# A change to a kernel

A Trainium2 kernel in raw Bass. Each change is traced through the code before it is run; then its result is given, and at the end why.

## The inputs

From the reference program:

~~~python
D_MODEL = 1024
BATCH = 1
SEQ = 512
DEPTH = 1
D_A = 512
HEAD_DIM_A = 128
N_HEADS_A = D_A // HEAD_DIM_A
CHUNK_A = 64
N_HEADS_B = 8
HEAD_DIM_B = 64
D_B = N_HEADS_B * HEAD_DIM_B
IDX_HEADS = 8
IDX_DIM = 64
TOPK_MAX = 256
Q_BLOCK = 128
N_BUCKETS = 32
MAX_DISTANCE = 128
ALPHA = (2 * DEPTH) ** 0.25
BETA = (8 * DEPTH) ** -0.25
LN_EPS = 1e-5
RMS_EPS = 1e-6
SPLITS = [D_A, D_A, D_A, D_A, D_B, D_B, D_B, D_B, IDX_HEADS * IDX_DIM, IDX_DIM, IDX_HEADS, D_MODEL, D_MODEL]
N_IN = sum(SPLITS)
kernel_name = "hgrn2_dsa_gated_hybrid_deepnorm"
_drawn_inputs = setup_inputs
def setup_inputs(seed: int = 0) -> dict:
    key = jax.random.key(seed)
    ks = jax.random.split(key, 12)
    f32 = jnp.float32
    x = jax.random.normal(ks[0], (BATCH, SEQ, D_MODEL), f32)
    w_in = jax.random.normal(ks[1], (DEPTH, D_MODEL, N_IN), f32) * D_MODEL ** -0.5
    b_in = jax.random.normal(ks[2], (DEPTH, N_IN), f32) * 0.02
    w_up_a = jax.random.normal(ks[3], (DEPTH, D_A, D_MODEL), f32) * (D_A ** -0.5) * BETA
    w_up_b = jax.random.normal(ks[4], (DEPTH, D_B, D_MODEL), f32) * (D_B ** -0.5) * BETA
    w_out = jax.random.normal(ks[5], (DEPTH, D_MODEL, D_MODEL), f32) * (D_MODEL ** -0.5) * BETA
    lb_logits = jax.random.normal(ks[6], (DEPTH, D_A), f32) * 0.5
    norm_a_g = 1.0 + 0.02 * jax.random.normal(ks[7], (DEPTH, D_A), f32)
    rel_bias = jax.random.normal(ks[8], (N_BUCKETS, N_HEADS_B), f32) * 0.5
    ln_g = 1.0 + 0.02 * jax.random.normal(ks[9], (DEPTH, D_MODEL), f32)
    ln_b = 0.02 * jax.random.normal(ks[10], (DEPTH, D_MODEL), f32)
    return {"x": x, "w_in": w_in, "b_in": b_in, "w_up_a": w_up_a, "w_up_b": w_up_b, "w_out": w_out,
            "lb_logits": lb_logits, "norm_a_g": norm_a_g, "rel_bias": rel_bias, "ln_g": ln_g, "ln_b": ln_b}
def setup_inputs(seed=0):
    import zlib
    import numpy as np
    out = dict(_drawn_inputs(seed))
    spreads = {}
    factors = {'b_in': 8.0,
     'w_up_b': 2.876,
     'norm_a_g': 8.0,
     'rel_bias': 8.0,
     'ln_g': 2.845,
     'ln_b': 2.92}
    for name, (base, spread) in spreads.items():
        noise = np.random.default_rng([zlib.crc32(name.encode()), seed]).standard_normal(out[name].shape)
        drawn = base * np.exp(spread * noise) if base else spread * noise
        out[name] = __import__('jax').numpy.asarray(drawn.astype(out[name].dtype))
    for name, factor in factors.items():
        out[name] = (out[name] * factor).astype(out[name].dtype)
    return out
~~~

## The kernel

This version passes the check below. Parts that the changes do not touch are left out, as marked.

~~~python
from contextlib import ExitStack
import numpy as np
import concourse.bass as bass
from concourse import mybir
F32 = mybir.dt.float32
F32R = mybir.dt.float32r
I32 = mybir.dt.int32
ALU = mybir.AluOpType
ACT = mybir.ActivationFunctionType
P = 128
D_MODEL, SEQ, DEPTH = 1024, 512, 1
D_A = D_B = 512
HEADS_A, HEADS_B, HEADS_I = 4, 8, 8
# ... lines 14 to 17 left out
KT = D_MODEL // P
TB = SEQ // P
UW = 256
QSCALE = 64 ** -0.5
# ... lines 22 to 28 left out
UNITS = ["kiwi", "qi0", "qi1", "zb0", "zb1", "za0", "za1", "qb0", "kb0", "vb0", "qb1", "kb1", "vb1",
         "ia0", "ia1", "fa0", "fa1", "qa0", "qa1", "ga0", "ga1", "ga2", "ga3",
         "gb0", "gb1", "up0", "gb2", "up1", "gb3", "up2", "up3"]
NMAIN = len(UNITS)
# ... lines 33 to 36 left out
WKI = 64 + HEADS_I
NPROJ = [sum(n != "kiwi" and not n.startswith("up") for n in UNITS[:u]) for u in range(NMAIN + 1)]
# ... lines 39 to 45 left out
TREE = [("diag", 0), ("lv", 0), ("lv", 1), ("lv", 2), ("128", 0),
        ("lv", 3), ("256", 0), ("lv", 4), ("256", 1), ("lv", 5), ("lv", 6)]
NTREE = len(TREE)
Q_DOTS = 4 * 3
Q_ITEM = [39 + 2 * (i // 2) if i < 16 else 55 + 4 * ((i - 16) // 2) // 3 for i in range(len(ITEMS))]
Q_GROUP = [Q_ITEM[4 * n + 3] + 4 for n in range(len(GROUPS))]
Q_PREP = (64, 68)
Q_NEAR = (72, 78)
# ... lines 54 to 61 stand in the diff
    plan = {}
    for b, first, per in ((1, 18, 1.8), (2, 27, 1.8), (3, 36, 1.8)):
        for r in range(ROUNDS):
            plan.setdefault(first + int(r / per), []).append((b, r))
    return plan
def hybrid_kernel(nc, x_t, x_tok, w_units, w_kiwi, b_cols, b_ia, b_vb, lb_cols, g_cols, rel_bias,
                  ln_g, ln_b, one_hot, ident, causal, tree_masks, out):
    with ExitStack() as ctx:
        def sb(name, shape, dt=F32, stack=ctx):
            return stack.enter_context(nc.sbuf_tensor(name, shape, dt))
        def sem(name):
            return ctx.enter_context(nc.semaphore(name))
        sb("align", [P, (ALIGNED - DMA_SCRATCH - CONST_BYTES) // 4])
        x_hi, x_lo = (sb(n, [P, KT, SEQ], F32R) for n in ("x_hi", "x_lo"))
        w_raw = sb("w_raw", [P, 2, KT * UW])
        w_hi, w_lo = (sb(n, [P, 2, KT, UW], F32R) for n in ("w_hi", "w_lo"))
# ... lines 78 to 80 left out
        with ExitStack() as s:
# ... lines 82 to 86 left out
            wi_t = score[TB - 1][64:WKI, :]
            relus = sb("relus", [P, 2, SEQ], stack=s)
            v_b = sb("v_b", [P, TB, D_B], stack=s)
            with ExitStack() as s2:
                kiwi_raw = sb("kiwi_raw", [P, KT, WKI], stack=s2)
                kiwi_hi, kiwi_lo = (sb(n, [P, KT, WKI], F32R, s2) for n in ("kiwi_hi", "kiwi_lo"))
# ... lines 93 to 114 left out
        with ExitStack() as s:
            o_hi, o_lo = (sb(n, [P, 8, SEQ], F32R, s) for n in ("o_hi", "o_lo"))
            m_hi, m_lo = (sb(n, [P, KT, SEQ], F32R, s) for n in ("m_hi", "m_lo"))
            g_b = sb("g_b", [P, 4, SEQ], stack=s)
            mix = sb("mix", [P, 2, SEQ], stack=s)
        with ExitStack() as s:
            y_sb = sb("y_sb", [P, TB, D_MODEL], stack=s)
        sb("over", [P, U1 // 4])
        with ExitStack() as s:
            v_a = sb("v_a", [P, TB, D_A], stack=s)
            gate_a = sb("gate_a", [P, KT, SEQ], stack=s)
        with ExitStack() as s:
# ... lines 127 to 129 left out
            x_raw = sb("x_raw", [P, KT, SEQ], stack=s)
        with ExitStack() as s:
            ln_gb = sb("ln_gb", [P, 2, D_MODEL], stack=s)
# ... lines 133 to 137 left out
        ones_sb = sb("ones_sb", [P, P])
# ... lines 139 to 150 left out
        stats, aggr, rstd = sb("stats", [P, TB, 2, 6]), sb("aggr", [P, TB, 2]), sb("rstd", [P, TB, 2])
        ps = [ctx.enter_context(nc.psum_tensor(f"bank{i}", [P, 512], F32)) for i in range(8)]
        proj_bank, log_bank, turn_bank, out_bank = ps[0:2], ps[2:4], ps[4:6], ps[6:8]
        kiwi_bank = out_bank[0]
        up_bank = log_bank + turn_bank
        y_bank = [out_bank + proj_bank, log_bank + turn_bank]
# ... lines 157 to 163 stand in the diff
        consts_in, table_in, row_out, t5_in = sem("consts_in"), sem("table_in"), sem("row_out"), sem("t5_in")
        t5_done, logit_far = sem("t5_done"), sem("logit_far")
        ln_in = sem("ln_in")
        res_in = [sem(f"res_in{t}") for t in range(TB)]
        y_out = sem("y_out")
        table_full, table_done = sem("table_full"), sem("table_done")
        pool_set, bias_q_done = sem("pool_set"), sem("bias_q_done")
        lb_step, lb_exp, lb_log, dve_step = (sem(n) for n in ("lb_step", "lb_exp", "lb_log", "dve_step"))
        x_hi_done, x_lo_done = sem("x_hi_done"), sem("x_lo_done")
        hi_done, lo_done, lo_dve = sem("hi_done"), sem("lo_done"), sem("lo_dve")
        part_done = sem("part_done")
        proj_out = [sem(f"proj_out{j}") for j in range(2)]
        log_full, log_out = sem("log_full"), [sem(f"log_out{j}") for j in range(2)]
        turn_full, turn_out = sem("turn_full"), [sem(f"turn_out{j}") for j in range(2)]
        pv_done, recur_done = sem("pv_done"), sem("recur_done")
        out_out = [sem(f"out_out{j}") for j in range(2)]
        up_out = [sem(f"up_out{j}") for j in range(4)]
        w_idx_done, relu_used, pen_done = sem("w_idx_done"), sem("relu_used"), sem("pen_done")
        logit_pre, exp_done, rcp_done, norm_done = (sem(n) for n in ("logit_pre", "exp_done", "rcp_done", "norm_done"))
        z_sig, gate_a_done = sem("z_sig"), sem("gate_a_done")
        f_dve, f_act, cum_done, k_done = (sem(n) for n in ("forget_dve", "forget_act", "cum_done", "k_done"))
        seg_decay, rl_done, near_done = sem("seg_decay"), sem("rl_done"), sem("near_done")
        reset_set, far_done = sem("reset_set"), sem("far_done")
        dist_end, dist_done = sem("dist_end"), sem("dist_done")
        att_zero, att_done = sem("att_zero"), sem("att_done")
        fac_done, qk_done = sem("fac_done"), sem("qk_done")
        sq_done, rms_done, branch_a = (sem(n) for n in ("sq_done", "rms_done", "branch_a"))
        o_hi_done, o_lo_done = sem("o_hi_done"), sem("o_lo_done")
        mix_done, m_hi_done, m_lo_done = (sem(n) for n in ("mix_done", "m_hi_done", "m_lo_done"))
        y_full, y_aggr = sem("y_full"), sem("y_aggr")
        ln_log, ln_rstd, y_done = sem("ln_log"), sem("ln_rstd"), sem("y_done")
        rounds = topk_rounds()
        def unit_width(u):
            return WKI if u < NMAIN and UNITS[u] == "kiwi" else UW
        def raw(u):
            return kiwi_raw if u == 0 else w_raw[:, u % 2, :].rearrange("p (k n) -> p k n", k=KT)
        def split_target(u, kiwi, over_x, ring):
            if u == 0:
                return kiwi
            if NMAIN <= u < NMAIN + 2:
                c = (u - NMAIN) * UW
                return over_x[:, :, c:c + UW]
            return ring[:, u % 2, :, :]
        def wait_split_target(eng, u):
            gb3, up2, up3 = (UNITS.index(n) for n in ("gb3", "up2", "up3"))
            last = {NMAIN: gb3, NMAIN + 1: gb3, NMAIN + 2: up2, NMAIN + 3: up3}.get(u, u - 2)
            if last >= 1:
                eng.wait_ge(part_done, parts(last, 1))
# ... lines 212 to 221 stand in the diff
            eng.wait_ge(log_out[idx % 2], idx // 2 + 1)
        def wait_turn_out(eng, idx):
            eng.wait_ge(turn_out[idx % 2], idx // 2 + 1)
        def wait_tree_out(eng, p):
            wait_log_out(eng, TREE0 + NTREE * (p + 1) - 2)
            wait_log_out(eng, TREE0 + NTREE * (p + 1) - 1)
        def wait_lvl_multiplied(eng, p, lv):
            eng.wait_ge(log_full, TREE0 + NTREE * p + TREE.index(("lv", lv)) + 1)
# ... lines 230 to 233 left out
        def rows(h):
            return slice(64 * (h % 2), 64 * (h % 2) + 64)
        def queries(b):
            return slice(b * P, b * P + P)
        def tree_at(q):
            return [(p, n) for p in range(2) for n in range(NTREE) if Q_TREE[p] + TREE_AT[n] == q]
# ... lines 240 to 253 left out
        def wait_dist(eng, p, lv):
            eng.wait_ge(dist_done, 6 * p + lv)
# ... lines 256 to 263 left out
        def level_distance(engine, p, lv):
            h = LEVELS[lv]
            c = groups(flat(cum[:, 2 * p:2 * p + 2, :]), h)
            return engine.tensor_tensor(groups(dec[:, lv % 2, :], h), c,
                                        c[:, :, h - 1:h].broadcast_to([P, 2 * SEQ // (2 * h), 2 * h]), ALU.subtract)
        block = ctx.enter_context(nc.Block())
        @block.sync
        def _(sp):
            def load_half(u, a):
                c = slice(a * KT // 2 * UW, (a + 1) * KT // 2 * UW)
# ... lines 274 to 283 stand in the diff
                for a in range(2):
                    load_half(u, a)
                if u == 3:
                    sp.wait_ge(table_done, 1)
                    sp.dma_start(t5_row, table[:]).then_inc(row_out, 16)
                if u == 5:
                    sp.wait_ge(row_out, 16)
                    slid = bass.AP(t5_row.tensor, t5_row.offset, [[1, P], [T5W, HEADS_B], [1, 2 * P]])
                    sp.dma_start(t5_turned[:], slid).then_inc(t5_in, 16)
            sp.wait_ge(recur_done, HEADS_A)
            sp.dma_start(ln_gb[:, 0, :], ln_g.partition_broadcast(P)).then_inc(ln_in, 16)
            sp.dma_start(ln_gb[:, 1, :], ln_b.partition_broadcast(P)).then_inc(ln_in, 16)
            sp.wait_ge(mix_done, KT)
            for t in range(TB):
                sp.dma_start(x_res[:, t, :], x_tok[t]).then_inc(res_in[t], 16)
            for t in range(TB):
                for half in range(2):
                    c = slice(half * 512, half * 512 + 512)
                    sp.wait_ge(y_done, 2 * t + half + 1)
                    sp.dma_start(out[t][:, c], y_sb[:, t, c]).then_inc(y_out, 16)
            sp.wait_ge(y_out, 16 * 2 * TB)
        @block.tensor
        def _(pe):
            def split_product(dst, a_hi, a_lo, b_hi, b_lo, first, last):
                nc.tensor.matmul(dst, a_hi, b_hi, start=first, stop=False)
                nc.tensor.matmul(dst, a_hi, b_lo, start=False, stop=False)
                return nc.tensor.matmul(dst, a_lo, b_hi, start=False, stop=last)
# ... lines 311 to 318 stand in the diff
            def quarter_f(u, i, j):
                if j == 0:
                    wait_bank(u, i)
                c = slice(i * P, i * P + P)
                for k in range(4 * j, 4 * j + 4):
                    if i == 0:
                        wait_piece(u, k)
                    mm = split_product(proj_bank[i][:], w_hi[:, u % 2, k, c], w_lo[:, u % 2, k, c],
                                       x_hi[:, k, :], x_lo[:, k, :], k == 0, k == KT - 1)
                if j == 1:
# ... lines 329 to 347 stand in the diff
                    done = kiwi(k)
                    if k < KT - 1:
                        first_qi(0, k)
                done.then_inc(part_done, 1)
                first_qi(0, KT - 1).then_inc(part_done, 1)
                for k in range(KT // 2, KT):
                    done = first_qi(1, k)
                done.then_inc(part_done, 1)
            def quarter_t(u, i, j):
# ... lines 357 to 359 left out
                for k in range(KT):
                    if i == 0 and j == 0:
                        wait_piece(u, k)
                    mm = split_product(proj_bank[i][:, j * UW:(j + 1) * UW], x_hi[:, k, tk], x_lo[:, k, tk],
                                       w_hi[:, u % 2, k, :], w_lo[:, u % 2, k, :], k == 0, k == KT - 1)
                if j == 1:
                    mm.then_inc(part_done, 1)
            def turn_wi():
                pe.wait_ge(wi_done, 1)
                pe.wait_ge(early_in, 32)
                for t in range(TB):
                    mm = nc.tensor.transpose(turn_bank[0][:, t * HEADS_I:(t + 1) * HEADS_I], wi_t[:, queries(t)],
                                             id_sb[64:WKI, 64:WKI])
                mm.then_inc(wi_turned, 1)
            def quarter_up(u, i, j):
# ... lines 375 to 379 left out
                elif fill < 4:
# ... lines 381 to 383 left out
                c = slice(i * P, i * P + P)
                for k in range(4 * j, 4 * j + 4):
                    if i == 0:
                        wait_piece(u, k)
                    mm = split_product(up_bank[fill % 4][:], w_hi[:, u % 2, k, c], w_lo[:, u % 2, k, c],
# ... lines 389 to 395 left out
            def dots(i):
                b, h = DOTS[i]
                dst = log_slot(i)
# ... lines 399 to 407 left out
            def scores(i):
                b, h = ITEMS[i]
                dst = log_slot(QK0 + i)
# ... lines 411 to 442 left out
            def tree(p, n):
                kind, m = TREE[n]
                idx = TREE0 + NTREE * p + n
                dst = log_slot(idx)
# ... lines 447 to 486 left out
                else:
                    pe.wait_ge(far_done, 6 * p + 6)
                    for t in range(2):
                        mm = nc.tensor.matmul(dst[:, t * 256:t * 256 + 256], far[:, 2, m, queries(t)],
# ... lines 491 to 504 left out
            def mean_square(h):
# ... lines 506 to 508 left out
                nc.tensor.matmul(turn_bank[i % 2][:], ones_sb[:], square[:, h % 2, :], start=True,
                                 stop=True).then_inc(turn_full, 1)
            def side(q):
# ... lines 512 to 524 left out
                for h in range(HEADS_A):
                    if q == Q_TREE[h // 2] + 8:
                        recur(h)
                    if q == Q_TREE[h // 2] + 9:
                        mean_square(h)
            def t5_table():
                pe.wait_ge(table_in, 32)
# ... lines 532 to 537 stand in the diff
                    i, j = q // 2, q % 2
                    if name.startswith("up"):
                        quarter_up(u, i, j)
                    elif name[:2] in ("vb", "ia"):
                        quarter_t(u, i, j)
                    else:
                        quarter_f(u, i, j)
                    if (u, q) == (2, 1):
                        t5_table()
                        pe.wait_ge(pool_set, 1)
                    side(4 * u + q)
            for half in range(2):
                wait_lo(pe, NMAIN + 2 * half + 1, 4)
                for t in range(TB):
# ... lines 552 to 554 left out
                    elif half == 0:
                        pe.wait_ge(proj_out[t - 2], NPROJ[NMAIN])
                    else:
                        pe.wait_ge(up_out[t], 2 * KT // 4)
                    for k in range(KT):
                        if half == 0 and t == 0:
                            pe.wait_ge(m_lo_done, k + 1)
                        m = m_hi[:, k, queries(t)], m_lo[:, k, queries(t)]
                        if half == 0:
                            mm = split_product(bank[:], *m, x_hi[:, k, :], x_lo[:, k, :], k == 0, k == KT - 1)
                        else:
                            mm = split_product(bank[:].rearrange("p (s n) -> p s n", s=2), *m,
                                               w_hi[:, :, k, :], w_lo[:, :, k, :], k == 0, k == KT - 1)
# ... lines 568 to 584 stand in the diff
            def leave_bank(u, i):
                name = UNITS[u]
                kind = name[:2]
                if kind in ("vb", "ia", "up") or (name == "kiwi" and i == 1):
                    return
                act.wait_ge(part_done, parts(u, i))
                tile = 0 if name == "kiwi" else 2 * int(name[2]) + i
                c = 2 * u + i
                func, b_col, scale = ACT.Identity, bias[:, c:c + 1], 1.0
                if kind == "ki":
                    nc.scalar.activation(k_hi2[0:64, :], kiwi_bank[0:64, :], ACT.Identity,
                                         bias=bias[0:64, c:c + 1]).then_inc(k_hi_done, 1)
                    nc.scalar.activation(wi_t, kiwi_bank[64:WKI, :], ACT.Identity,
                                         bias=bias[64:WKI, c:c + 1]).then_inc(wi_done, 1)
                    return
                elif kind == "qi":
# ... lines 601 to 604 left out
                elif kind == "qb":
                    dst, b_col, scale = q_b[:, tile, :], bias_q[:, c:c + 1], QSCALE
                    act.wait_ge(bias_q_done, 1)
                elif kind == "kb":
                    dst = k_b[:, tile, :]
                elif kind in ("zb", "za"):
                    n = 2 * (u - UNITS.index("zb0")) + i
                    if n == 0:
                        act.wait_ge(x_lo_done, KT)
                    nc.scalar.activation(gate_a[:, n, :], proj_bank[i][:], ACT.Sigmoid, bias=b_col).then_inc(z_sig, 1)
                    return
                elif kind in ("fa", "qa"):
                    dst = (cum if kind == "fa" else q_a)[:, tile, :]
                    if name == "fa0" and i == 0:
                        act.wait_ge(pen_done, TB - 1)
                elif kind == "ga":
                    dst = gate_a[:, tile, :]
# ... lines 622 to 624 left out
                else:
                    dst, func = g_b[:, tile % 4, :], ACT.Sigmoid
# ... lines 627 to 630 left out
                nc.scalar.activation(dst, proj_bank[i][:], func, bias=b_col, scale=scale).then_inc(proj_out[i], 1)
# ... lines 632 to 677 left out
            def near_factors(p):
# ... lines 679 to 687 left out
                for dst, src in ((far_f[:, 0, :, 0:4:2], ends[:, :, 1:8:4]), (far_f[:, 1, :, 1:4:2], ends[:, :, 2:8:4]),
                                 (far_f[:, 2, :, 2:3], ends[:, :, 3:4]), (far_f[:, 3, :, 1:2], ends[:, :, 4:5])):
                    nc.scalar.activation(dst, src, ACT.Exp).then_inc(seg_decay, 1)
# ... lines 691 to 693 left out
            def level_factors(p, lv):
                wait_dist(act, p, lv)
                h = LEVELS[lv]
                v = groups(dec[:, lv % 2, :], h)
                nc.scalar.activation(v[:, :, h:2 * h], v[:, :, h:2 * h], ACT.Exp).then_inc(fac_done, 1)
                nc.scalar.activation(v[:, :, 0:h], v[:, :, 0:h], ACT.Exp, scale=-1.0).then_inc(fac_done, 1)
# ... lines 700 to 726 left out
            def expand(p):
# ... lines 728 to 732 left out
                for i in range(0, P, 32):
                    block = strided(att[i:i + 32, 0, 0, i:i + 32], [[TB * SEQ, 2], [SEQ + P, TB], [1, 32]])
                    nc.scalar.activation(block, att_d[i:i + 32], ACT.Copy).then_inc(att_done, 1)
# ... lines 736 to 740 left out
            def inverse_rms(h):
                i = len(ITEMS) + h
                act.wait_ge(turn_full, i + 1)
                nc.scalar.activation(square[:, h % 2, :], turn_bank[i % 2][:], ACT.Ln,
# ... lines 745 to 748 left out
            def round_merged(m):
                act.wait_ge(mix_done, m + 1)
                nc.scalar.activation(m_hi[:, m, :], mix[:, m % 2, :], ACT.Copy).then_inc(m_hi_done, 1)
            def side(q):
# ... lines 753 to 759 left out
                for p in range(2):
                    at = q - Q_PREP[p]
                    if at == 0:
                        forget(p, 0)
                        forget(p, 1)
                    if at == 1:
                        forget(p, 2)
                        forget(p, 3)
                    if at == 2:
                        forget(p, 4)
# ... lines 770 to 777 stand in the diff
                    if q == Q_TREE[p] + 7:
                        expand(p)
                for h in range(HEADS_A):
                    if q == Q_TREE[h // 2] + 8:
                        squares(h)
                    if q == Q_TREE[h // 2] + 9:
                        inverse_rms(h)
            nc.scalar.preload_act_table_set("sigmoid_and_others")
# ... lines 786 to 802 stand in the diff
            act.dma_start(hot_sb[:], one_hot).then_inc(table_in, 16)
            for dst, src in ((lb[:, 0, :], lb_cols), (g_a[:], g_cols), (causal_sb[:], causal), (masks_sb[:], tree_masks),
                             (bias_ia[:], b_ia.partition_broadcast(P)), (bias_vb[:], b_vb.partition_broadcast(P))):
                act.dma_start(dst, src).then_inc(consts_in, 16)
            act.wait_ge(pool_set, 1)
            act.wait_ge(early_in, 32)
            for q in range(4 * NMAIN):
# ... lines 810 to 812 left out
                elif j == 2 and u >= 1:
                    leave_bank(u, 0)
                elif q == 7:
                    leave_bank(0, 0)
                if u >= 2 and j < 2:
                    split_hi(u + 1 + (u == NMAIN - 1), j)
                elif u >= NMAIN - 2:
                    split_hi(u + 2 + (u == NMAIN - 1), j - 2)
# ... lines 821 to 824 left out
                if q == Q_MERGE:
                    nc.scalar.preload_act_table_set("sigmoid_and_others")
                side(q)
                if Q_MERGE <= q < Q_MERGE + 4:
                    j = q - Q_MERGE
                    act.wait_ge(branch_a, HEADS_A)
                    z = z_a if j < 2 else z_b
                    nc.scalar.activation(flat(o_hi[:, 2 * j:2 * j + 2, :]), flat(z[:, 2 * j % 4:2 * j % 4 + 2, :]),
                                         ACT.Copy).then_inc(o_hi_done, 1)
                if Q_MERGE + 4 <= q < Q_MERGE + 8:
                    j = q - Q_MERGE - 4
                    if q == Q_MERGE + 4:
# ... lines 837 to 847 left out
            for t in range(TB):
                act.wait_ge(y_aggr, t + 1)
                nc.scalar.activation(rstd[:, t, 0:1], aggr[:, t, 1:2], ACT.Ln, bias=eps[:, 1:2]).then_inc(ln_log, 1)
# ... lines 851 to 853 left out
        def _(dve):
            steps = [0]
            def link(ins):
                steps[0] += 1
                ins.then_inc(dve_step, 1)
                dve.wait_ge(dve_step, steps[0])
            def split_x(k):
                dve.wait_ge(x_hi_done, k + 1)
                nc.vector.tensor_tensor(x_lo[:, k, :], x_raw[:, k, :], x_hi[:, k, :].bitcast(F32),
                                        ALU.subtract).then_inc(x_lo_done, 1)
            def lower_bound():
                nc.vector.tensor_tensor(lb[:, 1, :], lb[:, 0, :], lb[:, 0, :], ALU.subtract).then_inc(lb_step, 1)
# ... lines 866 to 868 left out
                nc.vector.tensor_tensor(lb[:, 4, :], lb[:, 2, :], lb[:, 3, :], ALU.mult).then_inc(lb_step, 1)
                dve.wait_ge(lb_step, 3)
                nc.vector.tensor_tensor(lb[:, 5, :], lb[:, 4, :], lb[:, 4, :], ALU.subtract).then_inc(lb_step, 1)
# ... lines 872 to 876 left out
            def leave_bank(u, i):
                name = UNITS[u]
                kind = name[:2]
                if name == "kiwi" and i == 0:
                    dve.wait_ge(k_hi_done, 1)
                    dve.wait_ge(wi_done, 1)
                    nc.vector.scalar_tensor_tensor(out=k_lo2[0:64, :], in0=kiwi_bank[0:64, :],
                                                   scalar=bias[0:64, 2 * u:2 * u + 1], in1=k_hi2[0:64, :].bitcast(F32),
                                                   op0=ALU.add, op1=ALU.subtract).then_inc(kiwi_out, 1)
# ... lines 886 to 888 left out
                elif kind == "qi":
                    c = 2 * u + i
                    for h in (4 * int(name[2]) + 2 * i, 4 * int(name[2]) + 2 * i + 1):
                        dve.wait_ge(q_hi_done, h + 1)
                        ins = nc.vector.scalar_tensor_tensor(
# ... lines 894 to 906 left out
                elif kind in ("zb", "za"):
                    n = 2 * (u - UNITS.index("zb0")) + i
                    dve.wait_ge(z_sig, n + 1)
                    nc.vector.scalar_tensor_tensor(out=z_part(n), in0=proj_bank[i][:],
                                                   scalar=bias[:, 2 * u + i:2 * u + i + 1], in1=gate_a[:, n, :],
                                                   op0=ALU.add, op1=ALU.mult).then_inc(proj_out[i], 1)
            def scale_w():
                dve.wait_ge(wi_turned, 1)
                nc.vector.tensor_scalar(
                    w_idx[:], turn_bank[0][:, 0:TB * HEADS_I].rearrange("p (t h) -> p t h", t=TB),
                    WSCALE, None, ALU.mult).then_inc(w_idx_done, 1)
            def add_score(i):
# ... lines 919 to 927 left out
                else:
                    dve.wait_ge(relu_used, i)
                    ins = nc.vector.scalar_tensor_tensor(out=score[b][:], in0=relus[:, i % 2, 0:n], scalar=w,
# ... lines 931 to 936 left out
            def topk_round(b, r):
                link(nc.vector.max(best8[:], score[b][:]))
                link(nc.vector.match_replace(score[b][:], best8[:], score[b][:], TAKEN))
                if r == ROUNDS - 1:
                    nc.vector.tensor_scalar(pen[b][:], score[b][:], TAKEN, NEG, ALU.not_equal,
                                            ALU.mult).then_inc(pen_done, 1)
            def move_probs(i):
# ... lines 944 to 948 left out
                nc.vector.tensor_copy(prob_t[:, i % 4, 0:n], turn_bank[i % 2][:, 0:n]).then_inc(turn_out[i % 2], 1)
# ... lines 950 to 968 left out
            def gate_group(n):
# ... lines 970 to 976 left out
                nc.vector.tensor_tensor(z, out_bank[n % 2][:, 0:2 * P].rearrange("p (c t) -> p c t", c=2), z,
                                        ALU.mult).then_inc(out_out[n % 2], 1)
            def forget(p, n):
# ... lines 980 to 990 left out
                elif n == 1:
                    dve.wait_ge(f_act, 5 * p + 2)
                    nc.vector.scalar_tensor_tensor(out=log_sig, in0=f, scalar=0.0, in1=d[:, 0, :], op0=ALU.min,
                                                   op1=ALU.subtract).then_inc(f_dve, 1)
                    dve.wait_ge(f_dve, 4 * p + 3)
                    nc.vector.tensor_tensor(logs[:, 1, :], log_sig, f, ALU.subtract).then_inc(f_dve, 1)
                else:
# ... lines 998 to 1001 left out
                    for a in range(2):
                        nc.vector.tensor_tensor_scan(cum[:, 2 * p + a, :], reset[:], log_sig[:, a * SEQ:a * SEQ + SEQ],
                                                     0.0, ALU.mult, ALU.add).then_inc(cum_done, 1)
            def near_products(p):
# ... lines 1006 to 1009 left out
                nc.vector.tensor_tensor(q_r[:], q_r[:], q_a[:, 2 * p:2 * p + 2, :], ALU.mult).then_inc(near_done, 1)
                nc.vector.tensor_tensor(k_l[:], k_l[:], k_a[:, 2 * p:2 * p + 2, :], ALU.mult).then_inc(near_done, 1)
            def far_factors(p):
                dve.wait_ge(seg_decay, 5 * (p + 1))
                for dst, x, y in ((far_f[:, 2, :, 1:2], far_f[:, 2, :, 2:3], far_g[:, :, 2:3]),
                                  (far_f[:, 3, :, 2:3], far_f[:, 3, :, 1:2], far_g[:, :, 5:6]),
                                  (far_f[:, 2, :, 0:1], far_f[:, 2, :, 1:2], far_g[:, :, 1:2]),
                                  (far_f[:, 3, :, 3:4], far_f[:, 3, :, 2:3], far_g[:, :, 6:7])):
                    link(nc.vector.tensor_tensor(dst, x, y, ALU.mult))
            def far_products_128(p):
# ... lines 1020 to 1022 left out
                for kind, (src, quad0) in enumerate(((k_l, 0), (q_r, 2))):
                    for a in range(2):
                        s4 = src[:, a, :].rearrange("p (b s t) -> p b s t", b=2, t=SEG)[:, :, quad0:quad0 + 2, :]
                        f4 = far_f[:, kind, a, :].rearrange("p (b s) -> p b s", b=2)
                        nc.vector.tensor_tensor(far[:, kind, a, :].rearrange("p (b s t) -> p b s t", b=2, t=SEG), s4,
                                                f4.unsqueeze(3).broadcast_to([P, 2, 2, SEG]),
                                                ALU.mult).then_inc(far_done, 1)
            def far_products_256(p):
                for kind, (src, half) in enumerate(((k_l, 0), (q_r, 256)), 2):
                    s4 = src[:, :, half:half + 256].rearrange("p a (s t) -> p a s t", t=SEG)
                    nc.vector.tensor_tensor(far[:, kind, :, :].rearrange("p a (s t) -> p a s t", t=SEG), s4,
                                            far_f[:, kind, :, :].unsqueeze(3).broadcast_to([P, 2, 4, SEG]),
                                            ALU.mult).then_inc(far_done, 1)
            def end_distance(p):
                if p:
                    dve.wait_ge(far_done, 6)
                    wait_lvl_multiplied(dve, 0, 0)
                c = flat(cum[:, 2 * p:2 * p + 2, :]).rearrange("p (s t) -> p s t", t=SEG)
                dve.wait_ge(cum_done, 2 * (p + 1))
                nc.vector.tensor_tensor(flat(k_l[:]).rearrange("p (s t) -> p s t", t=SEG),
                                        c[:, :, SEG - 1:SEG].broadcast_to([P, 2 * NSEG, SEG]), c,
                                        ALU.subtract).then_inc(dist_end, 1)
            def distance(p, lv):
                if lv > 2:
                    dve.wait_ge(qk_done, 2 * (6 * p + lv - 2))
                level_distance(nc.vector, p, lv).then_inc(dist_done, 1)
            def level_products(p, lv):
                h = LEVELS[lv]
                ring = (lv - 1) % 2
                dve.wait_ge(fac_done, 2 * (6 * p + lv))
                if lv > 2:
                    wait_lvl_multiplied(dve, p, lv - 2)
                elif p:
                    wait_lvl_multiplied(dve, 0, lv + 4)
                v = groups(dec[:, lv % 2, :], h)
                q = groups(flat(q_a[:, 2 * p:2 * p + 2, :]), h)
                k = groups(flat(k_a[:, 2 * p:2 * p + 2, :]), h)
                nc.vector.tensor_tensor(flat(q_c[:, ring]).rearrange("p (n t) -> p n t", t=h), v[:, :, h:2 * h],
                                        q[:, :, h:2 * h], ALU.mult).then_inc(qk_done, 1)
                nc.vector.tensor_tensor(groups(k_c[:, ring, :], h)[:, :, 0:h], v[:, :, 0:h], k[:, :, 0:h],
                                        ALU.mult).then_inc(qk_done, 1)
            def tree_place(p, n):
                kind, m = TREE[n]
                if kind in ("128", "256") or (kind == "lv" and m < 2):
# ... lines 1067 to 1079 left out
                before = ("lv", m - 1) if m > 2 else ("diag", 0)
                wait_log_out(dve, TREE0 + NTREE * p + TREE.index(before))
# ... lines 1082 to 1085 left out
            def gate_branch_a(h):
                dve.wait_ge(rms_done, h + 1)
                for name in ("za0", "za1"):
                    wait_proj_out(dve, name, 0)
                    wait_proj_out(dve, name, 1)
                root = square[:, h % 2, :]
                nc.vector.tensor_tensor(root, out_bank[h % 2][:], root, ALU.mult).then_inc(out_out[h % 2], 1)
                dve.wait_ge(out_out[h % 2], len(GROUPS) // 2 + h // 2 + 1)
# ... lines 1094 to 1104 stand in the diff
                dve.wait_ge(o_hi_done, j + 1)
                nc.vector.tensor_tensor(flat(o_lo[:, 2 * j:2 * j + 2, :]), flat(z[:, 2 * j % 4:2 * j % 4 + 2, :]),
                                        flat(o_hi[:, 2 * j:2 * j + 2, :]).bitcast(F32),
                                        ALU.subtract).then_inc(o_lo_done, 1)
            def merge(m):
                u = UNITS.index(f"up{m // 2}")
# ... lines 1111 to 1118 left out
                nc.vector.tensor_tensor(mx, up_bank[fa][:], gate_a[:, m, :], ALU.mult).then_inc(up_out[fa], 1)
                nc.vector.tensor_tensor(gb, up_bank[fb][:], gb, ALU.mult).then_inc(up_out[fb], 1)
# ... lines 1121 to 1124 left out
                nc.vector.tensor_tensor(m_lo[:, m, :], mx, m_hi[:, m, :].bitcast(F32),
                                        ALU.subtract).then_inc(m_lo_done, 1)
            def residual(t, half):
                c = slice(half * 512, half * 512 + 512)
                dve.wait_ge(y_full, TB * half + t + 1)
                dve.wait_ge(res_in[t], 16)
                link(nc.vector.scalar_tensor_tensor(out=y_sb[:, t, c], in0=x_res[:, t, c], scalar=ALPHA,
                                                    in1=y_bank[half][t][:], op0=ALU.mult, op1=ALU.add))
                link(nc.vector.bn_stats(stats[:, t, half, :], y_sb[:, t, c]))
            def side(q):
# ... lines 1135 to 1151 left out
                    topk_round(b, r)
                for i in items_at(q)[::2]:
                    invert_sums(i)
                if u and u + 1 in LO_DVE:
                    for piece in ((), (0,), (1, 2), (3,))[j]:
                        split_lo(u + 1, piece)
# ... lines 1158 to 1174 stand in the diff
                        distance(p, at + 3)
                for p, n in tree_at(q):
                    tree_place(p, n)
# ... lines 1178 to 1184 stand in the diff
                    if at == 3:
                        far_products_256(p)
                for h in range(HEADS_A):
                    if q == Q_TREE[h // 2] + 9:
                        gate_branch_a(h)
                if Q_MERGE <= q < Q_MERGE + 4:
                    split_branches(q - Q_MERGE)
# ... lines 1192 to 1213 stand in the diff
                side(q)
                if q == Q_ITEM[0] - 3:
                    lower_bound()
                if q == 8:
                    scale_w()
                if q == 10:
                    dve.wait_ge(table_full, 1)
                    nc.vector.tensor_copy(table[:], turn_bank[0][0:HEADS_B, 0:T5W]).then_inc(table_done, 1)
                if q in (Q_ITEM[0] - 8, Q_ITEM[0] - 6):
                    turn_t5(0 if q == Q_ITEM[0] - 8 else 4)
            merge(KT - 1)
            for t in range(TB):
                residual(t, 0)
            for t in range(TB):
                residual(t, 1)
# ... lines 1229 to 1239 stand in the diff
        def _(pool):
            nc.gpsimd.memset(ones_sb[:], 1.0 / P)
# ... lines 1242 to 1248 stand in the diff
                                        ALU.subtract).then_inc(lo_done, 1)
            def bias_and_penalty(i):
                b, h = ITEMS[i]
                if i == 0:
                    pool.wait_ge(consts_in, 16 * N_CONSTS)
                if h % 4 == 0:
# ... lines 1255 to 1278 left out
            def side(q):
                j = q % 4
                u = q // 4 + 1
                if u >= 2 and u not in LO_DVE:
                    for piece in ((0,), (1, 2), (3,), ())[j]:
                        split_lo(u, piece)
# ... lines 1285 to 1313 left out
def kernel(**inputs):
# ... lines 1315 to 1317 left out
    x, w_in, b_in = a["x"][0], a["w_in"][0], a["b_in"][0]
# ... lines 1319 to 1354 left out
~~~

## The check

Each version is built for the chip and then run in the instruction-level simulator with its race detector on. The run must end, and the outputs must be finite and agree with the reference within bounds. A version can fail by a data race, a semaphore race, a deadlock, NaN or inf, wrong values, a read of memory that it has not written, or a refusal by the build. The simulator fills memory that was never written with NaN and refuses most reads of bytes that still belong to an earlier tile. The race detector takes semaphore waits and drains, with what follows from them, as order. Queue order serves between TensorE's matmuls and transposes, except in the row-tile case below; on another engine it does not order a compute instruction's write after an earlier compute instruction's read, whatever the distance. It also counts as data races, when nothing orders them, two engines on one PSUM bank and 32-partition quadrant, reads included; two matmuls from different row tiles of one tiling mode into one bank and quadrant; and two Pool instructions in which different Q7 cores both read or both write the same 16 partitions, the cores being counted from each operand's start partition. A wait on an engine's compute instruction covers its earlier compute instructions. Most reads of SBUF or PSUM bytes last written under another tensor's name are refused, padding included.

## Change 1, to the kernel above

~~~diff
--- before.py
+++ after.py
@@ -54,8 +54,10 @@
 Q_TREE = (73, 82)
 TREE_AT = (0, 1, 1, 2, 3, 3, 4, 4, 5, 5, 6)
 Q_MERGE = Q_TREE[1] + 10
-LO_DVE = (0, 1) + tuple(range(Q_PREP[0] // 4 + 1, Q_MERGE // 4 + 2))
+LO_DVE = tuple(range(Q_PREP[0] // 4 + 1, Q_MERGE // 4 + 2))
 ROUNDS = TOPK // 8
+FIRST_BEHIND = (0, 2, 4, 6)
+WARM = 10
 DMA_SCRATCH, CONST_BYTES, ALIGNED = 4096, 128, 6144
 FAR_COPIES = [sum(b >= 2 and h % 4 < 2 for b, h in ITEMS[:i + 1]) for i in range(len(ITEMS))]
 def topk_rounds():
@@ -157,7 +159,10 @@
         t5_row = nc.dram_tensor("t5_row", [HEADS_B, T5W], F32).ap()
         x_in = [sem(f"x_in{k}") for k in range(KT)]
         w_in = [[sem(f"w_in{j}_{a}") for a in range(2)] for j in range(2)]
+        first_in = [sem(f"first_in{j}") for j in range(KT // 2)]
         early_in = sem("early_in")
+        kiwi_hi_done, kiwi_lo_done, first_hi_done, first_lo_done = (
+            sem(n) for n in ("kiwi_hi_done", "kiwi_lo_done", "first_hi_done", "first_lo_done"))
         k_hi_done, q_hi_done, wi_done, kiwi_out, k_twice = (
             sem(n) for n in ("k_hi_done", "q_hi_done", "wi_done", "kiwi_out", "k_twice"))
         kiwi_in, wi_turned = sem("kiwi_in"), sem("wi_turned")
@@ -212,10 +217,19 @@
         def parts(u, i):
             return 2 * u + i if u else 1
         def wait_lo(eng, u, n):
-            if u in LO_DVE:
+            if u < 2:
+                eng.wait_ge((kiwi_lo_done, first_lo_done)[u], n)
+            elif u in LO_DVE:
                 eng.wait_ge(lo_dve, 4 * LO_DVE.index(u) + n)
             else:
-                eng.wait_ge(lo_done, 4 * (u - sum(d < u for d in LO_DVE)) + n)
+                eng.wait_ge(lo_done, 4 * (u - 2 - sum(d < u for d in LO_DVE)) + n)
+        def wait_hi(eng, u, j):
+            if u == 0:
+                eng.wait_ge(kiwi_hi_done, j // 2 + 1)
+            elif u == 1:
+                eng.wait_ge(first_hi_done, j + 1)
+            else:
+                eng.wait_ge(hi_done, 2 * (u - 2) + j // 2 + 1)
         def wait_proj_out(eng, name, i):
             eng.wait_ge(proj_out[i], NPROJ[UNITS.index(name)] + 1)
         def wait_log_out(eng, idx):
@@ -274,10 +288,10 @@
                 sp.dma_start(w_raw[:, u % 2, c], w_units[u - 1][:, c]).then_inc(w_in[u % 2][a], 16)
             for k in range(KT):
                 sp.dma_start(x_raw[:, k, :], x_t[:, k, :]).then_inc(x_in[k], 16)
-                if k == 1:
-                    load_half(1, 0)
-                if k == 4:
-                    load_half(1, 1)
+                if k in FIRST_BEHIND:
+                    j = FIRST_BEHIND.index(k)
+                    c = slice(2 * j * UW, 2 * j * UW + 2 * UW)
+                    sp.dma_start(w_raw[:, 1, c], w_units[0][:, c]).then_inc(first_in[j], 16)
             for u in range(2, NU):
                 if u >= 3:
                     wait_lo(sp, u - 2, 4)
@@ -311,8 +325,6 @@
             def wait_piece(u, k):
                 if k % 2 == 0:
                     wait_lo(pe, u, k // 2 + 1)
-                if u == 0:
-                    pe.wait_ge(x_lo_done, k + 1)
             def wait_bank(u, i):
                 if NPROJ[u]:
                     pe.wait_ge(proj_out[i], NPROJ[u])
@@ -329,19 +341,20 @@
                     mm.then_inc(part_done, 1)
             def opening():
                 def kiwi(k):
+                    dst, first, last = kiwi_bank[0:WKI, :], k == 0, k == KT - 1
                     wait_piece(0, k)
-                    return split_product(kiwi_bank[0:WKI, :], kiwi_hi[:, k, :], kiwi_lo[:, k, :],
-                                         x_hi[:, k, :], x_lo[:, k, :], k == 0, k == KT - 1)
+                    pe.wait_ge(x_hi_done, k + 1)
+                    nc.tensor.matmul(dst, kiwi_hi[:, k, :], x_hi[:, k, :], start=first, stop=False)
+                    nc.tensor.matmul(dst, kiwi_lo[:, k, :], x_hi[:, k, :], start=False, stop=False)
+                    pe.wait_ge(x_lo_done, k + 1)
+                    return nc.tensor.matmul(dst, kiwi_hi[:, k, :], x_lo[:, k, :], start=False, stop=last)
                 def first_qi(i, k):
                     wait_piece(1, k)
                     c = slice(i * P, i * P + P)
                     return split_product(proj_bank[i][:], w_hi[:, 1, k, c], w_lo[:, 1, k, c],
                                          x_hi[:, k, :], x_lo[:, k, :], k == 0, k == KT - 1)
-                for k in range(3):
+                for k in range(KT // 2):
                     kiwi(k)
-                for k in range(KT // 2):
-                    if k == 2:
-                        kiwi(3)
                     first_qi(0, k)
                     first_qi(1, k)
                 for k in range(KT // 2, KT):
@@ -532,6 +545,9 @@
                 pe.wait_ge(w_idx_done, 1)
                 nc.tensor.matmul(turn_bank[0][0:HEADS_B, 0:T5W], rel_sb[:], hot_sb[:], start=True,
                                  stop=True).then_inc(table_full, 1)
+            pe.wait_ge(pool_set, 1)
+            for n in range(WARM):
+                nc.tensor.matmul(turn_bank[1][:, 0:P], ones_sb[:], ones_sb[:], start=True, stop=True)
             opening()
             for u, name in list(enumerate(UNITS))[2:]:
                 for q in range(4):
@@ -568,17 +584,17 @@
                     mm.then_inc(y_full, 1)
         @block.scalar
         def _(act):
-            def round_tiles(u, k):
+            def round_tiles(u, k, done):
                 nc.scalar.activation(split_target(u, kiwi_hi, x_hi, w_hi)[:, k, :], raw(u)[:, k, :],
-                                     ACT.Copy).then_inc(hi_done, 1)
+                                     ACT.Copy).then_inc(done, 1)
+            def split_first(j):
+                act.wait_ge(first_in[j], 16)
+                round_tiles(1, slice(2 * j, 2 * j + 2), first_hi_done)
             def split_hi(u, a):
-                if u == 0:
-                    act.wait_ge(kiwi_in, 16)
-                else:
-                    act.wait_ge(w_in[u % 2][a], 16 * (u // 2 + u % 2))
+                act.wait_ge(w_in[u % 2][a], 16 * (u // 2))
                 if a == 0:
                     wait_split_target(act, u)
-                round_tiles(u, slice(4 * a, 4 * a + 4))
+                round_tiles(u, slice(4 * a, 4 * a + 4), hi_done)
             def round_x(k):
                 act.wait_ge(x_in[k], 16)
                 nc.scalar.activation(x_hi[:, k, :], x_raw[:, k, :], ACT.Copy).then_inc(x_hi_done, 1)
@@ -770,8 +786,9 @@
                     if q == Q_NEAR[p] - 1:
                         near_factors(p)
                 for p in range(2):
-                    for lv in range(max(1, q - Q_TREE[p] + 2), min(6, q - Q_TREE[p] + 2) + 1):
-                        level_factors(p, lv)
+                    for lv in range(1, 7):
+                        if q == Q_TREE[p] + (-1, -1, 1, 2, 3, 4)[lv - 1]:
+                            level_factors(p, lv)
                 for p, n in tree_at(q):
                     tree_copy(p, n)
                 for p in range(2):
@@ -786,17 +803,14 @@
             act.dma_start(kiwi_raw[:].rearrange("p k n -> p (k n)"), w_kiwi).then_inc(kiwi_in, 16)
             act.dma_start(bias[:], b_cols).then_inc(early_in, 16)
             act.dma_start(id_sb[:], ident).then_inc(early_in, 16)
-            split_hi(0, 0)
-            round_x(0)
-            split_hi(0, 1)
-            round_x(1)
-            round_x(2)
-            split_hi(1, 0)
-            round_x(3)
-            round_x(4)
-            split_hi(1, 1)
-            for k in range(5, KT):
+            act.wait_ge(kiwi_in, 16)
+            round_tiles(0, slice(0, 4), kiwi_hi_done)
+            for k in range(KT):
                 round_x(k)
+                if k in FIRST_BEHIND:
+                    split_first(FIRST_BEHIND.index(k))
+                if k == 2:
+                    round_tiles(0, slice(4, 8), kiwi_hi_done)
             split_hi(2, 0)
             split_hi(2, 1)
             act.dma_start(rel_sb[:], rel_bias).then_inc(table_in, 16)
@@ -1094,11 +1108,12 @@
                 nc.vector.scalar_tensor_tensor(out=z_a[:, h, :], in0=root, scalar=g_a[:, h:h + 1], in1=z_a[:, h, :],
                                                op0=ALU.mult, op1=ALU.mult).then_inc(branch_a, 1)
             def split_lo(u, j):
-                dve.wait_ge(hi_done, 2 * u + j // 2 + 1)
+                wait_hi(dve, u, j)
                 k = slice(2 * j, 2 * j + 2)
+                done = (kiwi_lo_done, first_lo_done)[u] if u < 2 else lo_dve
                 nc.vector.tensor_tensor(split_target(u, kiwi_lo, x_lo, w_lo)[:, k, :], raw(u)[:, k, :],
                                         split_target(u, kiwi_hi, x_hi, w_hi)[:, k, :].bitcast(F32),
-                                        ALU.subtract).then_inc(lo_dve, 1)
+                                        ALU.subtract).then_inc(done, 1)
             def split_branches(j):
                 z = z_a if j < 2 else z_b
                 dve.wait_ge(branch_a, HEADS_A)
@@ -1158,17 +1173,17 @@
                 for p in range(2):
                     if q in (Q_PREP[p], Q_PREP[p] + 1, Q_PREP[p] + 2):
                         forget(p, q - Q_PREP[p])
-                    if q == Q_NEAR[p] - 1:
+                    if q == Q_NEAR[p] - (2, 1)[p]:
                         end_distance(p)
+                    if q == Q_TREE[p] - (2, 1)[p]:
+                        distance(p, 1)
+                        distance(p, 2)
                     if q == Q_NEAR[p]:
                         near_products(p)
-                    if q == Q_NEAR[p] + 1:
-                        far_factors(p)
                 for p in range(2):
                     at = q - Q_TREE[p]
-                    if at == -1:
-                        distance(p, 1)
-                        distance(p, 2)
+                    if at == 0:
+                        level_products(p, 1)
                     if 1 <= at <= 5:
                         level_products(p, at + 1)
                     if 1 <= at <= 3:
@@ -1178,7 +1193,7 @@
                 for p in range(2):
                     at = q - Q_TREE[p]
                     if at == 0:
-                        level_products(p, 1)
+                        far_factors(p)
                         distance(p, 3)
                     if at == 2:
                         far_products_128(p)
@@ -1192,22 +1207,11 @@
                 m = merged_at(q)
                 if m is not None:
                     merge(m)
-            split_lo(0, 0)
-            split_x(0)
-            split_lo(0, 1)
-            split_x(1)
-            split_lo(0, 2)
-            split_lo(0, 3)
-            split_x(2)
-            split_lo(1, 0)
-            split_x(3)
-            split_lo(1, 1)
-            split_x(4)
-            split_lo(1, 2)
-            split_x(5)
-            split_x(6)
-            split_lo(1, 3)
-            split_x(7)
+            for j in range(KT // 2):
+                split_lo(0, j)
+                split_x(2 * j)
+                split_lo(1, j)
+                split_x(2 * j + 1)
             dve.wait_ge(early_in, 32)
             nc.vector.tensor_scalar(bias_q[:], bias[:], QSCALE, None, ALU.mult).then_inc(bias_q_done, 1)
             for q in range(4 * NMAIN):
@@ -1229,11 +1233,16 @@
                 if t == 0:
                     dve.wait_ge(ln_in, 32)
                 nc.vector.bn_aggr(aggr[:, t, :], stats[:, t, :, :].rearrange("p a b -> p (a b)")).then_inc(y_aggr, 1)
+                dve.wait_ge(y_aggr, t + 1)
+                halves = slice(0, 512), slice(512, 1024)
+                for c in halves:
+                    y = y_sb[:, t, c]
+                    centred = nc.vector.scalar_tensor_tensor(out=y, in0=y, scalar=aggr[:, t, 0:1], in1=ln_gb[:, 0, c],
+                                                             op0=ALU.subtract, op1=ALU.mult)
+                link(centred)
                 dve.wait_ge(ln_rstd, t + 1)
-                for c in (slice(0, 512), slice(512, 1024)):
+                for c in halves:
                     y = y_sb[:, t, c]
-                    link(nc.vector.scalar_tensor_tensor(out=y, in0=y, scalar=aggr[:, t, 0:1], in1=ln_gb[:, 0, c],
-                                                        op0=ALU.subtract, op1=ALU.mult))
                     nc.vector.scalar_tensor_tensor(out=y, in0=y, scalar=rstd[:, t, 1:2], in1=ln_gb[:, 1, c],
                                                    op0=ALU.mult, op1=ALU.add).then_inc(y_done, 1)
         @block.gpsimd
@@ -1242,7 +1251,7 @@
             nc.gpsimd.memset(eps[:, 0:1], RMS_EPS)
             nc.gpsimd.memset(eps[:, 1:2], LN_EPS).then_inc(pool_set, 1)
             def split_lo(u, j):
-                pool.wait_ge(hi_done, 2 * u + j // 2 + 1)
+                wait_hi(pool, u, j)
                 k = slice(2 * j, 2 * j + 2)
                 nc.gpsimd.tensor_tensor(split_target(u, kiwi_lo, x_lo, w_lo)[:, k, :], raw(u)[:, k, :],
                                         split_target(u, kiwi_hi, x_hi, w_hi)[:, k, :].bitcast(F32),
~~~

### Trace

1. Hunks in order.
- Constants: `LO_DVE` loses 0 and 1; `FIRST_BEHIND` and `WARM` are new.
- Semaphores: `first_in[0..3]`, `kiwi_hi_done`, `kiwi_lo_done`, `first_hi_done`, `first_lo_done`.
- `wait_lo` re-indexed; `wait_hi` new.
- SP: unit 1 arrives in four pieces in `w_raw[:, 1]`.
- PE: `wait_piece` loses its `x_lo_done` wait; `opening` is reordered; ten warm matmuls write `turn_bank[1]` (ps[5]).
- ACT: `round_tiles` takes a semaphore; `split_first`, `split_hi` and the opening order change; level 2 factors move to offset -1.
- DVE: `split_lo` picks its semaphore; `end_distance`, `distance`, `far_factors` and `level_products(p, 1)` move; the opening becomes a loop; the layer-norm tail centres before `ln_rstd`.
- Pool: `split_lo` uses `wait_hi`.

2. Unit 1 loading. Piece j covers columns 2·j·256 to 2·j·256+512, which are k tiles 2j and 2j+1 of `raw(1)`. `split_first(j)` waits `first_in[j]` at 16 and rounds `slice(2j, 2j+2)`. Each semaphore has one DMA, so no increments mix. SP issues the pieces after x tiles 0, 2, 4, 6, and ACT consumes them after the same k. All four pieces are written before they are read.

3. Does `w_in` still count right? Unit 1 no longer increments `w_in[1]`. Unit 2 needs 16·1 on `w_in[0]`, unit 3 needs 16·1 on `w_in[1]` (its first DMA), unit 4 needs 32, unit 5 needs 32. `16 * (u // 2)` matches each. SP reloads slot 1 for u=3 after `wait_lo(sp, 1, 4)`, which is `first_lo_done` ≥ 4. DVE reached that after `first_hi_done`, which ACT gave after `first_in`; both readers and the old DMA writes are covered.

4. `hi_done` now starts at unit 2: two increments per unit, so unit 2 piece 0 waits 1, unit 2 piece 3 waits 2, unit 3 piece 0 waits 3. `wait_hi` gives `2 * (u - 2) + j // 2 + 1`, the same numbers. `lo_done` was `u` minus the DVE units below it, including 0 and 1; it is now `u - 2` minus the rest, unchanged. `lo_dve` counts only the late units, and the index shrank by two with the removed producers. Printed users agree.

5. Opening loops, hunting a cycle. ACT: kiwi 0..3, x0, piece 0, x1, x2, piece 1, kiwi 4..7, x3, x4, piece 2, x5, x6, piece 3, x7. DVE: kiwi_lo 0, x_lo 0, first_lo 0, x_lo 1; then kiwi_lo 1 and on. For j=2 `wait_hi(dve, 0, 2)` wants `kiwi_hi_done` 2, issued after piece 1, with nothing in ACT's list waiting on DVE. PE at k=0 wants `kiwi_lo_done` 1, `x_hi_done` 1, `x_lo_done` 1, `first_lo_done` 1; at k=7 it wants `x_lo_done` 8, and pieces 4 were taken at k=6. All counts are reached: 4, 4, 8, 8, 2, 4. No cycle.

6. The removed wait was `if u == 0: pe.wait_ge(x_lo_done, k + 1)`. Is x_lo read earlier than it is ready? `kiwi(k)` now waits it before the third matmul, and `first_qi(i, k)` always follows `kiwi(k)`: for k<4 in the same trip, for 4..6 likewise, k=7 after the loop, and the last `first_qi(1, k)` loop after that. Closed. The kiwi group opens with `start=first` in ps[6], the others in ps[0] and ps[1]. The Trainium skill's PSUM page says a first matmul clears bits over its own bank and quadrants, so the three open groups do not clear each other. `part_done` still reads 1, 2, 3 in `parts` order.

7. Warm matmuls. `ones_sb` is memset on Pool and `pool_set` is on a later Pool memset; a wait covers the earlier one. The operands are fp32 [128,128], output 128 columns of ps[5], legal. Could another engine touch ps[5] then? Any reader of `turn_bank[1]` needs a PE result made later in PE's queue, so its wait covers these matmuls. They use the full array, start and stop set, leaving no group open. `turn_full` is not incremented.

8. Level factors. The old range gave lv 1 at offset -1, lv 2 at 0, lv 3 at 1, up to lv 6 at 4. The tuple moves only lv 2, to -1. `fac_done` order stays 1..6, then p=1. `wait_dist` asks 6p+2, given by `distance(p, 2)` at DVE q=71 (p=0) or 81 (p=1), no later than ACT's 72 and 81.

9. DVE around p=0. `end_distance(0)` goes to q=70, after `forget(0, 2)` at 66; it waits `cum_done` ≥ 2. `distance(0, 1)` and `(0, 2)` go to 71 and read the same `cum`, covered by that wait. `near_factors(0)` on ACT at 71 finds `dist_end`. Is `k_l` or `dec` still scratch at 70 or 71? `forget(1, 2)` also runs at 70, after `end_distance(0)` in the loop, and uses names `d` and `logs` whose bindings are left out, as are the placements of `k_l` and `dec`. That cannot be settled from the printed lines.

10. p=1: `far_factors(1)` moved from 79 to 82, so its `link` waits no longer precede `distance(1, 1)` at 81, which overwrites `dec`. Who orders the DVE reads of `dec` by `level_products(0, 5)` and `(0, 6)` at 77 and 78? PE's tree step for lv 6 must consume `qk_done`, and `tree_place(0, 10)` at 79 on DVE takes that PSUM result. Its precise `log_full` wait is left out, but the product it places depends on those reads. ACT's use of `dec` was before `fac_done` 12, already waited. Closed to that extent.

11. `level_products(p, 1)` now precedes `far_factors` and `tree_place`. It waits `fac_done` 2 or 14; that implies `distance(p, 1)` and all earlier DVE work. For p=1 `wait_lvl_multiplied(dve, 0, 5)` frees ring 0. `distance(p, 3)` still follows it and waits `qk_done` ≥ 2(6p+1). `far_factors` keeps its links before `far_products_128` at offset 2, and `near_products` precedes both.

12. Tail. `bn_aggr` increments `y_aggr`, DVE waits t+1, then both halves are centred in place with `aggr[:, t, 0:1]`. `ln_in` was waited at t=0. Only the second op is linked; waiting on it covers the first. Then `ln_rstd`, scale, and `y_done` twice per t. ACT only reads the variance column, so nobody overwrites. (y − mean)·g·rstd + b is kept. Eight new semaphores leave a modest list.

13. Weighing. No printed count, wait or shape breaks. The riskiest new accesses are the early writes of `k_l` at q=70 and `dec` at 71, supported by `dve.wait_ge(cum_done, 2 * (p + 1))` for their inputs, with aliasing unprinted. The forecast is a pass, with a data race there as the main alternative.

Verdict before the run: it passes the check (chance of passing: 76 in 100).

### Result

The version passed the check. It also gave the right result on a Trainium2 chip.

## Why change 1 passed

A near version failed with a data race:

~~~text
RaceCondition: Single-core race (core 0)
READ(x_hi) without proper synchronization with prior op WRITE(x_hi) which is Activation instruction #5, but this READ is only synchronized with Activation instructions through #4.
Prior Instruction I-3248 : ACT Activation wait:S[x_in0]>=16 out=[dt.float32r@x_hi_set:[[4096, 128], [1, 512]]] in=[dt.float32@x_raw_set:[[4096, 128], [1, 512]], 0, 1, 0] func=ActivationFunctionType.Copy  update:S[x_hi_done]++1
[cut]
~~~

From that version to this one:

~~~diff
--- before.py
+++ after.py
@@ -344,4 +344,5 @@
                     dst, first, last = kiwi_bank[0:WKI, :], k == 0, k == KT - 1
                     wait_piece(0, k)
+                    pe.wait_ge(x_hi_done, k + 1)
                     nc.tensor.matmul(dst, kiwi_hi[:, k, :], x_hi[:, k, :], start=first, stop=False)
                     nc.tensor.matmul(dst, kiwi_lo[:, k, :], x_hi[:, k, :], start=False, stop=False)
@@ -1173,7 +1174,7 @@
                     if q in (Q_PREP[p], Q_PREP[p] + 1, Q_PREP[p] + 2):
                         forget(p, q - Q_PREP[p])
-                    if q == Q_NEAR[p] - 2:
+                    if q == Q_NEAR[p] - (2, 1)[p]:
                         end_distance(p)
-                    if q == Q_NEAR[p] - 1:
+                    if q == Q_TREE[p] - (2, 1)[p]:
                         distance(p, 1)
                         distance(p, 2)
~~~

The easiest place to break is `kiwi(k)` in the opening. `wait_piece` used to run `pe.wait_ge(x_lo_done, k + 1)` before any matmul of unit 0. DVE makes `x_lo` after `dve.wait_ge(x_hi_done, k + 1)`, so that one wait also ordered the reads of `x_hi`. The change moves the `x_lo` wait below the two matmuls that read `x_hi`. What remains above them at k = 0, `kiwi_lo_done` 1, reaches back only to the first rounding of `kiwi_hi`, which ACT issues before `round_x(0)`. The line `pe.wait_ge(x_hi_done, k + 1)` closes the gap.

The near version lacks that line. Its message names ACT I-3248, waiting on `x_in0` and writing `x_hi`, as Activation instruction #5, with the read ordered only through #4. The reader is cut; it is likely the first kiwi matmul at k = 0, with #4 the first `kiwi_hi` rounding. The checker's rule comes from the stated check: order follows from semaphore waits and drains.

The other differing lines matter for p = 1. There `end_distance(1)` would fall at q = 76 and wait `far_done` 6, which `far_products_256(0)` supplies later in the same DVE pass: a hang by the code, though no message shown here reports it. The present `(2, 1)[p]` puts it at 77, and `distance(1, 1)` at 81, after `level_products(0, 6)` at 78.

The trace in hindsight. Step 5 carried the forecast: it lists `x_hi_done` 1 among the waits at k = 0 and finds no cycle. Of the removed wait, step 6 asked only whether `x_lo` is read too early; it missed that the removed wait also ordered `x_hi`, so the line that decides the near version was counted but not weighed. Steps 9 and 10 did not ask why p = 1 keeps `end_distance` at 77. Step 13 ranked the early writes of `k_l` and `dec` as riskiest; that doubt rested on left-out bindings. The pass shows the checker found no race there on this run. Step 10's ordering through `tree_place(0, 10)` also rested on a left-out `log_full` wait.

To carry over. When a wait moves below some matmuls, list every operand it ordered, including those covered only through its producer's own waits, and find the line that still orders each one. When a DVE step moves earlier, check that the count it waits for is not issued later on that same queue.
